# Retiming of the B1 and B2 weight preparation and of the hgB constant around the boundary between the A and B passes

A Trainium2 kernel in Tile, reviewed for correctness before it was run.

## The reference

~~~python
import math
import jax, jax.numpy as jnp
from jax import lax
import numpy as np
D_MODEL = 1024
BATCH = 1
SEQ = 2048
DEPTH = 1
DEC_BATCH = 8
DEC_SEQ = 1
PAST_LEN = 2048
PAGE_SIZE = 128
D_A = 512
HD_A = 64
H_A = D_A // HD_A
KV_A = 2
G_A = H_A // KV_A
WINDOW = 128
N_BUCKETS = 32
MAX_DIST = 128
D_B = 512
H_B = 8
DH_B = D_B // H_B
CHUNK_B = 128
D_C = 512
H_C = 4
DK_TOT = D_C // 2
DK_C = DK_TOT // H_C
DV_C = D_C // H_C
GLA_RANK = 16
GLA_TAU = 16.0
GLA_CHUNK = 64
D_MIX = D_A + D_B + D_C
EPS = 1e-6
NEG = -1e30
SPLITS = [D_A, KV_A * HD_A, KV_A * HD_A, D_A,
          D_B, D_B, D_B,
          DK_TOT, DK_TOT, D_C, D_C, GLA_RANK]
D_IN = sum(SPLITS)
kernel_name = "hymba_swa_gmlp_gla_step"
def rmsnorm(x, g):
    xf = x.astype(jnp.float32)
    y = xf * lax.rsqrt(jnp.mean(xf * xf, axis=-1, keepdims=True) + EPS)
    return (y * g.astype(jnp.float32)).astype(x.dtype)
def t5_bucket(dist):
    n = np.maximum(dist, 0)
    max_exact = N_BUCKETS // 2
    large = max_exact + (np.log(np.maximum(n, 1) / max_exact) / np.log(MAX_DIST / max_exact)
                         * (N_BUCKETS - max_exact)).astype(np.int32)
    large = np.minimum(large, N_BUCKETS - 1)
    return np.where(n < max_exact, n, large).astype(np.int32)
def rel_bias_lookup(rel_bias, dist):
    b = jnp.take(rel_bias.astype(jnp.float32), jnp.asarray(t5_bucket(dist)), axis=0)
    return jnp.moveaxis(b, -1, 0).reshape(KV_A, G_A, *dist.shape)
def attend_sinks(q, k, v, bias, mask, sink):
    logits = jnp.einsum('...qkgd,...skd->...kgqs', q, k).astype(jnp.float32) * (HD_A ** -0.5)
    logits = jnp.where(mask, logits + bias, NEG)
    s = sink.astype(jnp.float32).reshape(KV_A, G_A)[:, :, None]
    lse = jnp.logaddexp(jax.nn.logsumexp(logits, axis=-1), s)
    p = jnp.exp(logits - lse[..., None])
    return jnp.einsum('...kgqs,...skd->...qkgd', p.astype(v.dtype), v)
def swa_prompt(q, k, v, rel_bias, sink):
    B, S = q.shape[:2]
    nb = S // WINDOW
    qb = q.reshape(B, nb, WINDOW, KV_A, G_A, HD_A)
    pad = ((0, 0), (WINDOW, 0), (0, 0), (0, 0))
    kb = jnp.pad(k, pad).reshape(B, nb + 1, WINDOW, KV_A, HD_A)
    vb = jnp.pad(v, pad).reshape(B, nb + 1, WINDOW, KV_A, HD_A)
    keys = jnp.concatenate([kb[:, :-1], kb[:, 1:]], axis=2)
    vals = jnp.concatenate([vb[:, :-1], vb[:, 1:]], axis=2)
    i = np.arange(WINDOW)[:, None]
    j = np.arange(2 * WINDOW)[None, :]
    dist = i + WINDOW - j
    band = (dist >= 0) & (dist < WINDOW)
    kpos = np.arange(nb)[:, None, None] * WINDOW + j[None] - WINDOW
    mask = (band[None] & (kpos >= 0))[:, None, None]
    o = attend_sinks(qb, keys, vals, rel_bias_lookup(rel_bias, dist), mask, sink)
    return o.reshape(B, S, D_A)
def swa_sample(q, k, v, buf_k, buf_v, rel_bias, sink):
    Bd, T = q.shape[:2]
    Wb = buf_k.shape[1]
    keys = jnp.concatenate([buf_k.astype(k.dtype), k], axis=1)
    vals = jnp.concatenate([buf_v.astype(v.dtype), v], axis=1)
    dist = np.arange(T)[:, None] + Wb - np.arange(Wb + T)[None, :]
    mask = (dist >= 0) & (dist < WINDOW)
    o = attend_sinks(q.reshape(Bd, T, KV_A, G_A, HD_A), keys, vals,
                     rel_bias_lookup(rel_bias, dist), mask, sink)
    return o.reshape(Bd, T, D_A), keys[:, T:], vals[:, T:]
def chunk_mlp(u, v_raw, w_s, b_s, ln_g, ln_b):
    B, T = u.shape[:2]
    L = CHUNK_B if T % CHUNK_B == 0 else T
    nc = T // L
    vf = v_raw.astype(jnp.float32)
    mu = jnp.mean(vf, axis=-1, keepdims=True)
    var = jnp.mean(jnp.square(vf - mu), axis=-1, keepdims=True)
    vn = (vf - mu) * lax.rsqrt(var + EPS) * ln_g.astype(jnp.float32) + ln_b.astype(jnp.float32)
    wm = jnp.where(np.tril(np.ones((L, L), bool)), w_s[:, :L, :L].astype(jnp.float32), 0.0)
    mix = jnp.einsum('hij,bcjhd->bcihd', wm, vn.reshape(B, nc, L, H_B, DH_B))
    mix = mix + b_s[:, :L].astype(jnp.float32).T[:, :, None]
    out = u.astype(jnp.float32) * mix.reshape(B, T, D_B)
    return out.astype(u.dtype), vn.astype(u.dtype)
def gla(q, k, v, log_a, s0):
    B, T = q.shape[:2]
    L = math.gcd(T, GLA_CHUNK)
    nc = T // L
    f = lambda t, d: t.astype(jnp.float32).reshape(B, nc, L, H_C, d)
    q = f(q, DK_C) * (DK_C ** -0.5)
    k = f(k, DK_C)
    v = f(v, DV_C)
    b = jnp.cumsum(f(log_a, DK_C), axis=2)
    q_dec = q * jnp.exp(b)
    k_inv = k * jnp.exp(-b)
    causal = np.tril(np.ones((L, L), bool))
    att = jnp.where(causal, jnp.einsum('bnqhd,bnshd->bnhqs', q_dec, k_inv), 0.0)
    o = jnp.einsum('bnhqs,bnshv->bnqhv', att, v)
    b_last = b[:, :, -1]
    k_dec = k * jnp.exp(b_last[:, :, None] - b)
    dS = jnp.einsum('bnshd,bnshv->bnhdv', k_dec, v)
    def step(S, xs):
        a, d = xs
        return a[..., None] * S + d, S
    S_fin, S_prev = lax.scan(step, s0.astype(jnp.float32),
                             (jnp.moveaxis(jnp.exp(b_last), 1, 0), jnp.moveaxis(dS, 1, 0)))
    o = o + jnp.einsum('bnqhd,nbhdv->bnqhv', q_dec, S_prev)
    return o.reshape(B, T, H_C, DV_C), S_fin
def layer(x, g_norm, w_in_l, w_out_l, sink_l, sw_l, sb_l, ln_g_l, ln_b_l, wup_l, bup_l, gn_l,
          rel_bias, buf_k, buf_v, s0):
    B, T = x.shape[:2]
    h = rmsnorm(x, g_norm)
    proj = h @ w_in_l
    offs = [int(o) for o in np.cumsum(SPLITS)[:-1]]
    (qa, ka, va, ga, ub, vb, gb, qc, kc, vc, gc, lr) = jnp.split(proj, offs, axis=-1)
    ka = ka.reshape(B, T, KV_A, HD_A)
    va = va.reshape(B, T, KV_A, HD_A)
    if buf_k is None:
        ya = swa_prompt(qa, ka, va, rel_bias, sink_l)
        wb = min(WINDOW, T)
        new_k, new_v = ka[:, T - wb:], va[:, T - wb:]
    else:
        ya, new_k, new_v = swa_sample(qa, ka, va, buf_k, buf_v, rel_bias, sink_l)
    yb, v_rows = chunk_mlp(ub, vb, sw_l, sb_l, ln_g_l, ln_b_l)
    log_a = jax.nn.log_sigmoid((lr @ wup_l + bup_l).astype(jnp.float32)) / GLA_TAU
    oc, S_fin = gla(qc, kc, vc, log_a, s0)
    oc = oc * lax.rsqrt(jnp.mean(oc * oc, axis=-1, keepdims=True) + EPS)
    yc = (oc * gn_l.astype(jnp.float32).reshape(H_C, DV_C)).reshape(B, T, D_C).astype(x.dtype)
    y = jnp.concatenate([ya * jax.nn.silu(ga), yb * jax.nn.silu(gb), yc * jax.nn.silu(gc)], axis=-1)
    x = x + (y @ w_out_l).astype(x.dtype)
    return x, new_k, new_v, S_fin.astype(x.dtype), v_rows
def setup_inputs(seed: int = 0) -> dict:
    key = jax.random.key(seed)
    ks = jax.random.split(key, 20)
    nrm = lambda k, shape, s: jax.random.normal(k, shape, jnp.float32) * s
    wb = min(WINDOW, PAST_LEN)
    return {
        "x_prompt": nrm(ks[0], (BATCH, SEQ, D_MODEL), 1.0),
        "x_sample": nrm(ks[1], (DEC_BATCH, DEC_SEQ, D_MODEL), 1.0),
        "state_swa_k": nrm(ks[2], (DEPTH, DEC_BATCH, wb, KV_A, HD_A), 1.0),
        "state_swa_v": nrm(ks[3], (DEPTH, DEC_BATCH, wb, KV_A, HD_A), 1.0),
        "state_gla": nrm(ks[4], (DEPTH, DEC_BATCH, H_C, DK_C, DV_C), 0.5),
        "rel_bias": nrm(ks[5], (N_BUCKETS, H_A), 0.5),
        "norm_g": 1.0 + nrm(ks[6], (DEPTH, D_MODEL), 0.01),
        "w_in": nrm(ks[7], (DEPTH, D_MODEL, D_IN), D_MODEL ** -0.5),
        "sinks": nrm(ks[8], (DEPTH, H_A), 0.5),
        "spatial_w": nrm(ks[9], (DEPTH, H_B, CHUNK_B, CHUNK_B), 0.5 * CHUNK_B ** -0.5),
        "spatial_b": 1.0 + nrm(ks[10], (DEPTH, H_B, CHUNK_B), 0.01),
        "chunk_ln_g": 1.0 + nrm(ks[11], (DEPTH, D_B), 0.01),
        "chunk_ln_b": nrm(ks[12], (DEPTH, D_B), 0.01),
        "gla_w_up": nrm(ks[13], (DEPTH, GLA_RANK, DK_TOT), GLA_RANK ** -0.5),
        "gla_b_up": nrm(ks[14], (DEPTH, DK_TOT), 0.1),
        "gla_norm_g": 1.0 + nrm(ks[15], (DEPTH, D_C), 0.01),
        "w_out": nrm(ks[16], (DEPTH, D_MIX, D_MODEL), 0.5 * D_MIX ** -0.5),
        "final_norm_g": 1.0 + nrm(ks[17], (D_MODEL,), 0.01),
    }
def reference(x_prompt, x_sample, state_swa_k, state_swa_v, state_gla, rel_bias, norm_g, w_in, sinks,
              spatial_w, spatial_b, chunk_ln_g, chunk_ln_b, gla_w_up, gla_b_up, gla_norm_g, w_out,
              final_norm_g):
    xp, xs = x_prompt, x_sample
    s0_prompt = jnp.zeros((xp.shape[0], H_C, DK_C, DV_C), jnp.float32)
    kp_l, vp_l, sp_l, ks_l, vs_l, ss_l, cv_l = [], [], [], [], [], [], []
    for l in range(DEPTH):
        w = (norm_g[l], w_in[l], w_out[l], sinks[l], spatial_w[l], spatial_b[l], chunk_ln_g[l],
             chunk_ln_b[l], gla_w_up[l], gla_b_up[l], gla_norm_g[l], rel_bias)
        xp, kp, vp, sp, _ = layer(xp, *w, None, None, s0_prompt)
        xs, k_s, v_s, s_s, cv = layer(xs, *w, state_swa_k[l], state_swa_v[l], state_gla[l])
        kp_l.append(kp); vp_l.append(vp); sp_l.append(sp)
        ks_l.append(k_s); vs_l.append(v_s); ss_l.append(s_s); cv_l.append(cv)
    y_prompt = rmsnorm(xp, final_norm_g)
    y_sample = rmsnorm(xs, final_norm_g)
    return (y_prompt, y_sample, jnp.stack(kp_l), jnp.stack(vp_l), jnp.stack(sp_l),
            jnp.stack(ks_l), jnp.stack(vs_l), jnp.stack(ss_l), jnp.stack(cv_l))
_first_inputs = setup_inputs
def setup_inputs(seed=0):
    import zlib
    import numpy as np
    out = dict(_first_inputs(seed))
    spreads = {}
    factors = {}
    for name, (base, spread) in spreads.items():
        noise = np.random.default_rng([zlib.crc32(name.encode()), seed]).standard_normal(out[name].shape)
        drawn = base * np.exp(spread * noise) if base else spread * noise
        out[name] = __import__('jax').numpy.asarray(drawn.astype(out[name].dtype))
    for name, factor in factors.items():
        out[name] = (out[name] * factor).astype(out[name].dtype)
    return out
_narrow_inputs = setup_inputs
def setup_inputs(seed=0):
    out = dict(_narrow_inputs(seed))
    wider = {'rel_bias': 5.22,
     'norm_g': 4.22,
     'sinks': 12.0,
     'spatial_b': 12.0,
     'chunk_ln_g': 6.11,
     'chunk_ln_b': 6.46,
     'gla_norm_g': 12.0,
     'final_norm_g': 6.47}
    for name, times in wider.items():
        mean = out[name].mean()
        out[name] = (mean + times * (out[name] - mean)).astype(out[name].dtype)
    return out
_drawn_inputs = setup_inputs
def setup_inputs(seed=0):
    import zlib
    import numpy as np
    out = dict(_drawn_inputs(seed))
    spreads = {}
    factors = {'sinks': 3.231, 'spatial_b': 2.815, 'gla_norm_g': 2.68}
    for name, (base, spread) in spreads.items():
        noise = np.random.default_rng([zlib.crc32(name.encode()), seed]).standard_normal(out[name].shape)
        drawn = base * np.exp(spread * noise) if base else spread * noise
        out[name] = __import__('jax').numpy.asarray(drawn.astype(out[name].dtype))
    for name, factor in factors.items():
        out[name] = (out[name] * factor).astype(out[name].dtype)
    return out
~~~

## The kernel before

This version passed the check below.

Parts that the change does not touch are left out, as marked.

~~~python
import bisect
import math
from contextlib import ExitStack
import concourse.bass as bass
import concourse.tile as tile
from concourse import mybir
from concourse._compat import with_exitstack
from concourse.masks import make_identity
F32 = mybir.dt.float32
F16 = mybir.dt.float16
BF16 = mybir.dt.bfloat16
I32 = mybir.dt.int32
U32 = mybir.dt.uint32
AF = mybir.ActivationFunctionType
ALU = mybir.AluOpType
AX = mybir.AxisListType
PSUM = bass.MemoryType.PSUM
DRAM = bass.MemoryType.DRAM
SEQ = 2048
NB = 8
DM = 1024
DMIX = 1536
EPS = 1e-6
NCH = 8
CT = SEQ // NCH
NTILE = SEQ // 128
QS = 2.0 ** -15
PBIAS = 14.0 * math.log(2.0)
ETAB = 384
OFF = {}
# ... lines 31 to 35 left out
DIN = _o
@with_exitstack
def hybrid_step_kernel(ctx: ExitStack, tc: tile.TileContext, I, O):
    nc = tc.nc
    V, S, G, PE, SP = nc.vector, nc.scalar, nc.gpsimd, nc.tensor, nc.sync
    cst = ctx.enter_context(tc.tile_pool(name="cst", bufs=1))
    sm = ctx.enter_context(tc.tile_pool(name="sm", bufs=4))
    hp_ = ctx.enter_context(tc.tile_pool(name="hT", bufs=8))
    sl_ = ctx.enter_context(tc.tile_pool(name="slot", bufs=4))
    one = ctx.enter_context(tc.tile_pool(name="one", bufs=1))
    wk = ctx.enter_context(tc.tile_pool(name="wk", bufs=2))
    psp = ctx.enter_context(tc.tile_pool(name="psp", bufs=4, space=PSUM))
    psm = ctx.enter_context(tc.tile_pool(name="psm", bufs=4, space=PSUM))
    dr = ctx.enter_context(tc.tile_pool(name="dr", bufs=1, space=DRAM))
    cnt = [0]
    ONE = ("sinkc", "selc", "sw0", "sla", "slx", "sqd", "ski", "spr")
    TWO = ()
    VTB = 7
    FLD = 2.0
    MA0, MAD, MAS, MAP = 17, 6.5, 2.5, 21
    HT0, HTD, HTL = 22, 11, 18
    WB = {"pha": 1, "phb": 1, "yy": 6}
# ... lines 58 to 60 left out
    def small(shape, dt=F32, tag=None):
# ... lines 62 to 64 left out
        return sm.tile(shape, dt, tag=tag or f"sm{w}", name=nm("sm"), bufs=1 if tag in ONE else 2 if tag in TWO else 8 if w <= 16 else 4)
    def pbank():
        return psp.tile([128, 512], F32, tag="pp", name=nm("pp"))
    def mbank():
        return psm.tile([128, 512], F32, tag="mx", name=nm("mx"))
    def hbuf(shape, dt):
        return hp_.tile(shape, dt, tag="hT", name=nm("hb"))
    def slot(shape, dt):
        return sl_.tile(shape, dt, tag="slot", name=nm("sl"))
    def w4(tag, shape, dt=F32):
        return wk.tile(shape, dt, tag=tag, name=nm(tag), bufs=WB.get(tag, 2))
    y_d = dr.tile([SEQ + NB, DMIX], F32, name="y_d")
    e_d = dr.tile([8, ETAB], F32, name="e_d")
    hs_d = dr.tile([16, DM], F16, name="hs_d")
    ys_d = dr.tile([16, DMIX], F16, name="ys_d")
    sp_d = dr.tile([NB, DIN], F32, name="sp_d")
    sq_d = dr.tile([DIN // 16 + 8, 128 * 16], F32, name="sq_d")
# ... lines 82 to 85 left out
    ident = cst.tile([128, 128], F32, name="ident")
    ones = cst.tile([128, 128], F32, name="ones")
    upm = cst.tile([128, 128], F32, name="upm")
    gcol = cst.tile([128, 8], F32, name="gcol")
    gmax2 = cst.tile([128, 1], F32, name="gmax2")
    sinkb = cst.tile([128, 8], F32, name="sinkb")
    hs = cst.tile([128, 8, 32], F16, name="hs")
    selg = cst.tile([128, 8], F32, name="selg")
    LR = cst.tile([128, NTILE, 16], F32, name="LR")
    invs = cst.tile([128, 16], F32, name="invs")
    scal = cst.tile([128, 16], F32, name="scal")
    bup = cst.tile([128, 2], F32, name="bup")
    CHB = {1: 10, 2: 3, 4: 4}
    def chain(p, n):
        t = sm.tile([p, 8 * n], F32, tag=f"ch{n}", name=nm("ch"), bufs=CHB[n])
        return [t[:, i * n:(i + 1) * n] for i in range(8)]
    def rsqrt(ch, n):
        v, vh, y, b = ch[0], ch[1], ch[2], ch[3]
        V.tensor_scalar(out=vh, in0=v, scalar1=-0.5, scalar2=None, op0=ALU.mult)
        V.tensor_scalar(out=y.bitcast(I32), in0=v.bitcast(I32), scalar1=1, scalar2=None, op0=ALU.logical_shift_right)
        V.tensor_scalar(out=y.bitcast(I32), in0=y.bitcast(I32), scalar1=-1.0, scalar2=float(0x5F3759DF),
                        op0=ALU.mult, op1=ALU.add)
# ... lines 108 to 115 left out
    def pow2_scale(ch, base_inv, s_out, inv_out):
        T, e = ch[0].bitcast(I32), ch[1].bitcast(I32)
        V.tensor_scalar(out=e, in0=T, scalar1=24, scalar2=None, op0=ALU.logical_shift_right)
        si, ii = ch[2].bitcast(I32), ch[3].bitcast(I32)
        V.tensor_scalar(out=si, in0=e, scalar1=-1.0, scalar2=205.0, op0=ALU.mult, op1=ALU.add)
        V.tensor_scalar(out=ii, in0=e, scalar1=1.0, scalar2=float(base_inv), op0=ALU.mult, op1=ALU.add)
        V.tensor_scalar(out=s_out.bitcast(I32), in0=si, scalar1=23, scalar2=None, op0=ALU.logical_shift_left)
        V.tensor_scalar(out=inv_out.bitcast(I32), in0=ii, scalar1=23, scalar2=None, op0=ALU.logical_shift_left)
    SL = {}
    LOADP = {}
    INVI = {}
    def prep_slice(name, idx, cols, stage, dst, nload=1):
        n = sum(w for _, w in cols)
        inv = invs[:, idx:idx + 1]
        INVI[name] = inv
        st = {}
        def load_part(a, b):
# ... lines 133 to 154 left out
        def sq2():
# ... lines 156 to 163 left out
            gs = sm.tile([128, 8], F32, tag="gs", name=nm("gs"), bufs=3)
            V.tensor_scalar(out=gs, in0=gcol, scalar1=s, scalar2=None, op0=ALU.mult)
            st["gs"] = gs
        def split(a, b):
# ... lines 168 to 176 left out
            return f
        LOADP[name] = [(lambda a=a: load_part(a, a + 2)) for a in range(0, 8, 2)]
        return [load, sq, sq2, split(0, 4), split(4, 8)]
    def stage_h(n):
# ... lines 181 to 187 left out
    def dst_slot(n):
        return lambda: slot([128, 2, 8, n], F16)
    def dst_one(n):
        return lambda: one.tile([128, 2, 8, n], F16, tag="s1", name=nm("s1"))
# ... lines 192 to 219 left out
    def hs_prep():
# ... lines 221 to 226 left out
        h16 = sm.tile([128, 8, 16], F16, tag="h16", name="h16", bufs=1)
# ... lines 228 to 232 left out
    EV = []
# ... lines 234 to 241 left out
    COST = {"unit_va": 24 * 144, "unit_k": 24 * CT, "unit_q": 24 * CT, "unit_qkc": 24 * CT, "unit_f": 36 * 512}
    PASSES = ((0, 0), (0, 1), (1, 0))
# ... lines 244 to 264 left out
    scolA = cst.tile([128, 4, 8], F32, name="scolA")
    scolC = cst.tile([128, 4, 8], F32, name="scolC")
    slr = cst.tile([16, 8], F32, name="slr")
    def four_way(ps, n, lhs, ws):
        for i, w in enumerate(ws):
            g = 32 * (i % 4)
            PE.matmul(ps[g:g + 32, :n], lhs(i), w, start=(i < 4), stop=(i >= len(ws) - 4))
    def sample_proj(name, n, outs, keep=None):
        w = SL[name]
        inv = INVI[name]
        m = n % 128
        ps = mbank()
        four_way(ps, min(n, 512), lambda i: hs[:, i // 2, :], [w[:, i % 2, i // 2, 0:n] for i in range(16)])
        part = w4("yy", [128, 512])
        S.activation(out=part[:, :n], in_=ps[:, :n], func=AF.Copy, scale=inv)
        def columns():
            p2 = mbank()
            cols = range(n // 128) if keep is not None else ()
            todo = [(p2[:, ct * 8:ct * 8 + 8], part[:, ct * 128:(ct + 1) * 128]) for ct in cols]
            if m:
                todo.append((p2[:m, 32:40], part[:, n - m:n]))
            for o, a in todo:
                tc.keep_in_program_order(PE.matmul(o, a, selg, start=True, stop=True))
            if keep is not None:
                V.tensor_copy(out=keep.rearrange("p a b -> p (a b)"), in_=p2[:, 0:32])
            if m:
                V.tensor_copy(out=slr, in_=p2[:m, 32:40])
        if keep is not None or m:
            at(now[0] + 6, columns)
        if outs:
# ... lines 295 to 307 left out
    BM = {}
# ... lines 309 to 324 left out
    def lc_load():
# ... lines 326 to 328 left out
        relx = sm.tile([33, 8], F32, tag="relx", name="relx", bufs=1)
# ... lines 330 to 336 left out
    def lc_bias():
# ... lines 338 to 342 left out
        BM["t"] = one.tile([128, 8, 256], F32, tag="bm", name="BM")
# ... lines 344 to 360 left out
    cB = scal[:, 3:4]
    hgB = scal[:, 4:5]
    cq = scal[:, 5:6]
    hgC = scal[:, 6:7]
    def consts_A0():
        V.tensor_scalar(out=cS, in0=INVI["A0"], scalar1=INVI["A1"], scalar2=0.125 / (QS * QS), op0=ALU.mult, op1=ALU.mult)
        V.reciprocal(out=rS, in_=cS)
    def consts_A():
        V.tensor_scalar(out=hgA, in0=INVI["A2"], scalar1=0.5, scalar2=None, op0=ALU.mult)
        V.tensor_scalar(out=cA, in0=hgA, scalar1=INVI["A1"], scalar2=1.0 / QS, op0=ALU.mult, op1=ALU.mult)
    Qt, Kt, Vt, Gt = {}, {}, {}, {}
    def unit_k(c):
        def f():
# ... lines 374 to 387 left out
            if c == NCH - 1:
                kf = sm.tile([128, 128], F32, tag="kf", name="kf", bufs=1)
                V.tensor_scalar(out=kf, in0=ps[:, CT - 128:CT], scalar1=INVI["A1"], scalar2=None, op0=ALU.mult)
                def turn():
                    p2 = mbank()
# ... lines 393 to 398 left out
    def unit_va(c, j):
        def f():
            t = 2 * c + j
            ps = mm_tok("A1", 128, 144, c, j)
            vt = sm.tile([128, 2, 2, 64], F16, tag="vt", name=nm("vt"), bufs=VTB)
# ... lines 404 to 406 left out
            V.scalar_tensor_tensor(out=vt[:, :, 1, :], in0=pv, scalar=QS, in1=vt[:, :, 0, :],
                                   op0=ALU.mult, op1=ALU.subtract)
            V.tensor_scalar(out=LR[:, t, :], in0=ps[:, 128:144], scalar1=INVI["A1"], scalar2=None, op0=ALU.mult)
            if t == NTILE - 1:
                vo = small([128, 128])
                V.tensor_scalar(out=vo, in0=ps[:, 0:128], scalar1=INVI["A1"], scalar2=None, op0=ALU.mult)
                SP.dma_start(out=O["swa_v_prompt"][0, 0].rearrange("s k d -> s (k d)"), in_=vo)
        return f
# ... lines 415 to 437 left out
    def a_scores(n, hb):
        def f():
            c, j = divmod(n, 2)
            W = 256 if n else 128
            ko = j * 128 + (256 - W)
            L = w4("Lp", [128, 4, W])
# ... lines 444 to 459 left out
    def a_soft(n, hb):
        def f():
            L = ast[n, hb]["L"]
# ... lines 463 to 484 left out
    def a_split(n, hb):
        def f():
            st = ast[n, hb]
            L = st["L"]
            W = 256 if n else 128
            P = [w4("pha", [128, 4, W], F16), w4("phb", [128, 4, W], F16)]
# ... lines 491 to 494 left out
            if hb == 0:
                rc = sm.tile([128, 8], F32, tag="rc", name=nm("rc"), bufs=3)
# ... lines 497 to 499 left out
            V.reciprocal(out=r, in_=den2)
            V.tensor_scalar(out=rc[:, 4 * hb:4 * hb + 4], in0=r, scalar1=cA, scalar2=None, op0=ALU.mult)
            nt = 4 * (W // 128)
            PT = w4("pt", [128, 2, nt, 128], F16)
# ... lines 504 to 507 left out
    def a_pv(n, hb):
        def f():
# ... lines 510 to 512 left out
            PT = ast[n, hb]["PT"]
# ... lines 514 to 532 left out
    def consts_B():
        t = one.tile([128, 2048], F32, tag="bm", name="phB")
# ... lines 535 to 537 left out
        wsT["bs"] = sm.tile([128, 8], F32, tag="bs", name="bs", bufs=1)
# ... lines 539 to 558 left out
    def unit_vb(c, j):
        def f():
            ps = mm_tok("B0", 0, 512, c, j)
            if j == 0:
                vf[c] = w4("kk", [128, 2, 512])
            S.activation(out=vf[c][:, j, :], in_=ps, func=AF.Copy, scale=INVI["B0"])
        return f
    def unit_ub(c, j):
# ... lines 567 to 571 left out
    def ln_stats(src, p, nt):
# ... lines 573 to 577 left out
        ch = chain(p, nt)
        V.tensor_scalar(out=ch[0], in0=mv[:, :, 1], scalar1=EPS, scalar2=None, op0=ALU.add)
        r = rsqrt(ch, nt)
        nmr = ch[4]
# ... lines 582 to 621 left out
    Bm = cst.tile([128, 2, 16], F32, name="Bm")
    Bl = cst.tile([128, 2, 16], F32, name="Bl")
    Fs = cst.tile([128, 2, 16], F32, name="Fs")
    c0 = {}
    wup = []
    def load_wup():
        for hp in range(2):
            t = sm.tile([16, 128], F32, tag="vt", name=nm("wup"), bufs=VTB)
# ... lines 630 to 639 left out
        wst = sm.tile([96, 256], BF16, tag="vt", name="wst", bufs=VTB)
# ... lines 641 to 643 left out
        idb = sm.tile([128, 128], BF16, tag="vt", name="idb", bufs=VTB)
        gl["idb"] = idb
        V.tensor_copy(out=idb, in_=ident)
    def c0_up(g):
        def f():
# ... lines 649 to 668 left out
            for hp in range(2):
                ps = mbank()
                PE.matmul(ps, gl["wst"][:, hp * 128:(hp + 1) * 128], lrT, start=True, stop=True)
                V.tensor_scalar(out=bh[g][hp], in0=ps, scalar1=bup[:, hp:hp + 1], scalar2=None, op0=ALU.add)
        return f
    def c0_exp(g):
# ... lines 675 to 699 left out
    def alloc_C():
        s1f = one.tile([128, 2176], F32, tag="s1", name="s1c")
# ... lines 702 to 705 left out
    def consts_C():
        t = one.tile([128, 2048], F32, tag="bm", name="phC")
# ... lines 708 to 713 left out
        S.activation(out=Fs, in_=Fs, func=AF.Exp, scale=1.0 / 16.0)
        V.tensor_scalar(out=cq, in0=INVI["C0"], scalar1=0.125, scalar2=None, op0=ALU.mult)
    Et, QKc, vC = {}, {}, {}
    def c_exp(c):
# ... lines 718 to 726 left out
    def unit_qkc(c, w, hp):
        def f():
            ps = mm_col("C0", w * 256 + hp * 128, 128, c)
            if w == 0 and hp == 0:
                QKc[c] = w4("qk", [128, 2, 2, CT])
            V.scalar_tensor_tensor(out=QKc[c][:, w, hp, :], in0=ps[:, :CT], scalar=cq if w == 0 else INVI["C0"],
                                   in1=Et[c][:, w, hp, :], op0=ALU.mult, op1=ALU.mult)
        return f
    def unit_vc(c, j):
        def f():
            ps = mm_tok("C1", 0, 512, c, j)
            if j == 0:
                vC[c] = w4("Lp", [128, 2, 512])
            S.activation(out=vC[c][:, j, :], in_=ps, func=AF.Copy, scale=INVI["C1"])
        return f
    def unit_gc(c, j):
# ... lines 743 to 831 left out
    wos = cst.tile([128, 2], F32, name="wos")
    fin = {}
    def wo_sum(i):
        def f():
            st = slot([128, 4, DM], F32)
            SP.dma_start(out=st, in_=w_out[i * 512:(i + 1) * 512, :].rearrange("(k p) n -> p k n", p=128))
            if i == 0:
                fin["acc"] = sm.tile([128, 3], F32, tag="woacc", name="woacc", bufs=1)
# ... lines 840 to 866 left out
    FT = {}
    def f_load(t):
        def f():
            F = slot([128, 4096], F32)
# ... lines 871 to 885 left out
    def f_prep(t):
        def f():
            d = FT[t]
            d["inv"] = sm.tile([128, 1], F32, tag="finv", name=nm("finv"), bufs=4)
# ... lines 890 to 976 left out
    def sA_soft():
# ... lines 978 to 981 left out
        L = small([64, 128])
# ... lines 983 to 987 left out
        nb = small([64, 1])
        V.tensor_scalar(out=nb, in0=m2, scalar1=-1.0, scalar2=None, op0=ALU.mult)
        den, es = small([64, 1]), small([64, 1])
        S.activation(out=L, in_=L, func=AF.Exp, bias=nb, accum_out=den)
# ... lines 992 to 995 left out
        P = small([64, 128])
        V.tensor_scalar(out=P, in0=L, scalar1=r, scalar2=None, op0=ALU.mult)
        sa["P"] = P
    def sA_pv():
# ... lines 1000 to 1007 left out
        o1, o2 = small([64, 64]), small([64, 64])
        V.tensor_scalar(out=o1, in0=ps2[:64, 0:64], scalar1=sa["sel"][:, 0:1], scalar2=None, op0=ALU.mult)
        V.scalar_tensor_tensor(out=o2, in0=ps2[:64, 64:128], scalar=sa["sel"][:, 1:2], in1=o1, op0=ALU.mult, op1=ALU.add)
        th = small([64, 64])
# ... lines 1012 to 1044 left out
    def sC_la():
        ea = cst.tile([128, 2, 8], F32, name="sea")
# ... lines 1047 to 1051 left out
        for hp in range(2):
            V.tensor_scalar(out=xx[:, hp, :], in0=ps[:, hp * 8:hp * 8 + 8], scalar1=bup[:, hp:hp + 1], scalar2=None,
                            op0=ALU.add)
        S.activation(out=l, in_=xx, func=AF.Abs)
# ... lines 1056 to 1058 left out
        S.activation(out=sc["l"], in_=sc["l"], func=AF.Ln, bias=1.0)
    def sC_exp():
        l, xx, ea = sc["l"], sc["x"], sc["ea"]
        V.scalar_tensor_tensor(out=l, in0=xx, scalar=0.0, in1=l, op0=ALU.min, op1=ALU.subtract)
        S.activation(out=ea, in_=l, func=AF.Exp, scale=1.0 / 16.0)
        ei = cst.tile([128, 2, 8], F32, name="sei")
        S.activation(out=ei, in_=l, func=AF.Exp, scale=-1.0 / 16.0)
        sc["ei"] = ei
    def sC_load():
        sc["S"], sc["v"] = hbuf([128, 8, 2, 128], F32), hbuf([128, 8, 2, 128], F32)
        for e in range(2):
            for a in range(2):
                SP.dma_start(out=sc["S"][e * 64:e * 64 + 64, :, a, :],
                             in_=I["state_gla"][0, :, 2 * a + e].rearrange("t d v -> d t v"))
                SP.dma_start(out=sc["v"][e * 64:e * 64 + 64, :, a, :],
                             in_=bass.AP(tensor=sp_d.tensor, offset=OFF["vc"] + (2 * a + e) * 128,
                                         ap=[[0, 64], [DIN, 8], [1, 128]]))
        vr, gr = small([32, 128]), small([32, 128])
        gnr = small([32, 128])
        sc["vr"], sc["gr"], sc["gn"] = vr, gr, gnr
        SP.dma_start(out=vr, in_=bass.AP(tensor=sp_d.tensor, offset=OFF["vc"], ap=[[DIN, 8], [128, 4], [1, 128]]))
        SP.dma_start(out=gr, in_=bass.AP(tensor=sp_d.tensor, offset=OFF["gc"], ap=[[DIN, 8], [128, 4], [1, 128]]))
        SP.dma_start(out=gnr, in_=bass.AP(tensor=I["gla_norm_g"].tensor, offset=0, ap=[[0, 8], [128, 4], [1, 128]]))
    def sC_mix():
        q, k = scolC[:, 0:2, :], scolC[:, 2:4, :]
        qd = small([128, 2, 8], tag="sqd")
        V.scalar_tensor_tensor(out=qd, in0=q, scalar=0.125, in1=sc["ea"], op0=ALU.mult, op1=ALU.mult)
        ki = small([128, 2, 8], tag="ski")
        V.tensor_tensor(out=ki, in0=k, in1=sc["ei"], op=ALU.mult)
        pr = small([128, 2, 8], tag="spr")
        V.tensor_tensor(out=pr, in0=qd, in1=ki, op=ALU.mult)
        pads = hbuf([128, 2, 8 * 68], F32)
        G.memset(pads, 0.0)
        for i, src in ((0, qd), (1, pr)):
            pv = pads[:, i, :].rearrange("p (t c) -> p t c", c=68)
            for e in range(2):
                for hp in range(2):
                    o = hp * 34 + e
                    V.tensor_copy(out=pv[e * 64:e * 64 + 64, :, o], in_=src[e * 64:e * 64 + 64, hp, :])
        ps, pa = mbank(), mbank()
        for t in range(8):
            for hp in range(2):
                i = t * 2 + hp
                PE.matmul(ps[:32, 0:128], pads[:, 0, i * 32:(i + 1) * 32], sc["S"][:, t, hp, :],
                          start=(i == 0), stop=(i == 15))
        for i in range(16):
            PE.matmul(pa[:32, 0:1], pads[:, 1, i * 32:(i + 1) * 32], ones[:, 0:1], start=(i == 0), stop=(i == 15))
        at = small([32, 1])
        V.tensor_copy(out=at, in_=pa[:32, 0:1])
        o = small([32, 128])
        V.scalar_tensor_tensor(out=o, in0=sc["vr"], scalar=at, in1=ps[:32, 0:128], op0=ALU.mult, op1=ALU.add)
        sq = small([32, 128])
        ch = chain(32, 1)
        S.activation(out=sq, in_=o, func=AF.Square, accum_out=ch[4])
        V.tensor_scalar(out=ch[0], in0=ch[4], scalar1=1.0 / 128.0, scalar2=EPS, op0=ALU.mult, op1=ALU.add)
        r = rsqrt(ch, 1)
        y = small([32, 128])
        V.scalar_tensor_tensor(out=y, in0=o, scalar=r, in1=sc["gn"], op0=ALU.mult, op1=ALU.mult)
        th = small([32, 128])
        S.activation(out=th, in_=sc["gr"], func=AF.Tanh, scale=0.5)
        V.scalar_tensor_tensor(out=th, in0=th, scalar=1.0, in1=sc["gr"], op0=ALU.add, op1=ALU.mult)
        y2 = small([32, 128])
        V.scalar_tensor_tensor(out=y2, in0=y, scalar=0.5, in1=th, op0=ALU.mult, op1=ALU.mult)
        SP.dma_start(out=bass.AP(tensor=y_d.tensor, offset=SEQ * DMIX + 1024, ap=[[DMIX, 8], [128, 4], [1, 128]]), in_=y2)
    def sC_state():
        k = scolC[:, 2:4, :]
        for hp in range(2):
            eb = sc["ea"][:, hp, :].unsqueeze(2).to_broadcast([128, 8, 128])
            kb = k[:, hp, :].unsqueeze(2).to_broadcast([128, 8, 128])
            V.tensor_tensor(out=sc["S"][:, :, hp, :], in0=sc["S"][:, :, hp, :], in1=eb, op=ALU.mult)
            V.tensor_tensor(out=sc["v"][:, :, hp, :], in0=sc["v"][:, :, hp, :], in1=kb, op=ALU.mult)
            V.tensor_tensor(out=sc["S"][:, :, hp, :], in0=sc["S"][:, :, hp, :], in1=sc["v"][:, :, hp, :], op=ALU.add)
        for e in range(2):
            for a in range(2):
                SP.dma_start(out=O["gla_state_sample"][0, :, 2 * a + e].rearrange("t d v -> d t v"),
                             in_=sc["S"][e * 64:e * 64 + 64, :, a, :])
    def sF_prep():
        F = slot([128, 4096], F32)
        d = {"y": F[:NB, 0:1536], "x": F[:NB, 1536:2560],
             "h": F[:NB, 2560:4096].bitcast(F16).rearrange("p (a b) -> p a b", a=2)}
        sc["F"] = d
        SP.dma_start(out=d["y"], in_=y_d[SEQ:SEQ + NB, :])
        SP.dma_start(out=d["x"], in_=xs)
        d["inv"] = sm.tile([NB, 1], F32, tag="sfinv", name="sfinv", bufs=1)
        y_split(d, NB, d["inv"])
        for hl in range(2):
            SP.dma_start(out=ys_d[hl * 8:(hl + 1) * 8, :], in_=d["h"][:, hl, :])
        yT = sm.tile([128, 12, 16], F16, tag="ysT", name="ysT", bufs=1)
        SP.dma_start_transpose(out=yT, in_=ys_d)
        d["yT"] = sm.tile([128, 12, 32], F16, tag="ysP", name="ysP", bufs=1)
        G.memset(d["yT"], 0.0)
        G.tensor_copy(out=d["yT"][:, :, 0:16], in_=yT)
    def sF_unit():
        d = sc["F"]
        for half in range(2):
            cs = slice(half * 512, half * 512 + 512)
            ps = mbank()
            four_way(ps, 512, lambda i: d["yT"][:, i // 2, :],
                     [wo[i // 4][:, i % 2, (i // 2) % 2, cs] for i in range(24)])
            part = w4("yy", [128, 512])
            S.copy(part, ps)
            p2 = mbank()
            PE.matmul(p2[:8, :], selg, part, start=True, stop=True)
            V.scalar_tensor_tensor(out=d["x"][:, cs], in0=p2[:8, :], scalar=d["inv"], in1=d["x"][:, cs],
                                   op0=ALU.mult, op1=ALU.add)
        final_norm(d["x"], O["y_sample"].rearrange("b t d -> (b t) d"), d["y"][:, 0:1024], NB)
    def weave(units, side):
        total = sum(COST.get(u.__qualname__.split(".")[2], 24 * 512) for u in units) / 2400.0
        for i, fs in enumerate(side):
            at(now[0] + (i + 1) * total / len(side) - 1e-3, *fs)
        for u in units:
            u()
    def merge(*seqs):
        n = max((len(s) for s in seqs), default=0)
        out = [[] for _ in range(n)]
        for s in seqs:
            for i, fs in enumerate(s):
                out[i * n // len(s)] += fs
        return out
    def spread(steps, at, total):
        out = [[] for _ in range(total)]
        for s, i in zip(steps, at):
            out[min(i, total - 1)].append(s)
        return out
    if True:
        prA1 = prep_slice("A1", 0, [(OFF["ka"], 256), (OFF["lr"], 16)], stage_h(272), dst_one(272))
        prA0 = prep_slice("A0", 1, [(OFF["qa"], 512)], stage_h(512), dst_slot(512))
        prA2 = prep_slice("A2", 2, [(OFF["ga"], 512)], stage_h(512), dst_slot(512))
        x_load(0)
        startup_consts()
        x_load(1)
        prA1[0]()
        LOADP["A0"][0]()
        h_tile(0)
        prA1[1]()
        prA1[2]()
        h_tile(1)
        prA1[3]()
        prA1[4]()
        LOADP["A0"][1]()
        for f in LOADP["A0"][2:]:
            f()
        x_load(2)
        x_load(3)
        prA2[0]()
        lc_load()
        for f in prA0[1:]:
            f()
        consts_A0()
        prB = [prep_slice(f"B{i}", 3 + i, [(OFF[n], 512)], stage_slot(512), dst_slot(512))
               for i, n in enumerate(("vb", "gb", "ub"))]
        prC = [prep_slice(f"C{i}", 6 + i, [(OFF[n], 512)], stage_slot(512), dst_slot(512))
               for i, n in enumerate(("qc", "vc", "gc"))]
        def hp_steps(c):
            if c >= NCH:
                return []
            a, b = 2 * c, 2 * c + 1
            nx = [(lambda t=t: x_load(t)) for t in (a + 4, b + 4) if t < NTILE]
            return [[lambda: h_tile(a)], nx[:1], [], [lambda: h_tile(b)], nx[1:]]
        def unitsA(c):
            return [unit_va(c, 0), unit_va(c, 1), unit_k(c)] + [unit_q(c, i) for i in range(4)]
        def gatesA(c):
            return [unit_gate("A2", hgA, c, 0), unit_gate("A2", hgA, c, 1)]
        TQ, TG, TC = 15.68, 20.48, 25.92
        tg = [TQ * 2 + 5.12 * (n + 1) for n in range(4)]
        for n in range(4, NTILE):
            tg.append(2 * TQ + TG + TC * (n // 2 - 2) + TQ + 5.12 * (n % 2 + 1))
        TB = tg[-1]
        for m in range(32):
            n, hb = m // 2, m % 2
            t0 = MA0 + MAD * m
            at(t0, a_scores(n, hb))
            at(t0 + MAS, a_soft(n, hb), a_exp(n, hb, 0))
            at(t0 + 2 * MAS, a_exp(n, hb, 1))
            at(t0 + 3 * MAS, a_split(n, hb))
            at(max(t0 + MAP, tg[n] + 0.5 + hb), a_pv(n, hb))
        at(1.0, lambda: h_tile(2))
        at(2.0, lc_bias)
        at(3.0, lambda: h_tile(3))
        at(7.0, lc_bm(0))
        at(9.0, lc_bm(1))
        for t in range(4, NTILE):
            at(HT0 + HTD * (t - 4) - HTL, lambda t=t: x_load(t))
            at(HT0 + HTD * (t - 4), lambda t=t: h_tile(t))
        at(HT0 + HTD * 12, hs_prep)
        at(11.0, prA2[1])
        at(14.0, prA2[2], prA2[3])
        at(18.0, prA2[4], consts_A)
        tb = HT0 + HTD * 12 + 4
        for f, d in zip(LOADP["B0"] + prB[0][1:], (0, 3, 6, 9, 12, 20, 21.5, 24)):
            at(tb + d, f)
        tb += 24
        for i, f in enumerate(LOADP["B1"]):
            at(tb + 3 * i, f)
        tb = TB - 12
        for f, d in zip(prB[1][1:], (0, 8, 9.5, 11)):
            at(tb + d, f)
        ts = 2 * TQ + TG + 4 * TC + 18
        at(ts, lambda: sample_proj("A1", 272, [(0, 256, OFF["ka"])]))
        at(ts + 8, lambda: sample_proj("A0", 512, [], keep=scolA))
        at(ts + 16, lambda: sample_proj("A2", 512, [(0, 512, OFF["ga"])]))
        at(TB - 3, prB[2][0])
        for u in unitsA(0) + unitsA(1) + gatesA(0) + gatesA(1):
            u()
        for c in range(2, NCH):
            for u in unitsA(c) + gatesA(c):
                u()
        for c in range(NCH):
            units = [unit_vb(c, 0), unit_vb(c, 1), unit_gate("B1", hgB, c, 0), unit_gate("B1", hgB, c, 1),
                     unit_ub(c, 0), unit_ub(c, 1)]
            extra = []
            if c == 0:
                for f, d in zip(prB[2][1:], (0, 9, 10.5, 12)):
                    at(now[0] + d, f)
                V.tensor_scalar(out=hgB, in0=INVI["B1"], scalar1=0.5, scalar2=None, op0=ALU.mult)
                side = [[]] * 11 + [[lambda: V.tensor_scalar(out=cB, in0=hgB, scalar1=INVI["B2"], scalar2=None, op0=ALU.mult),
                                     consts_B]]
            else:
                side = mixB(c - 1)
            if c == 1:
                extra = spread([consts_B2, sA_load, sA_kT], [0, 1, 4], 6)
            if c == 2:
                extra = spread([sA_soft, sA_pv,
                                lambda: sample_proj("B0", 512, [(0, 512, OFF["vb"])]),
                                lambda: sample_proj("B1", 512, [(0, 512, OFF["gb"])]),
                                lambda: sample_proj("B2", 512, [(0, 512, OFF["ub"])])], [0, 2, 3, 4, 5], 6)
            if c == 3:
                extra = spread([sB], [2], 6)
            if c == 4:
                extra = spread([load_wup, alloc_C, c0_up(0), c0_up(1), c0_exp(0), c0_exp(1), c0_ln((0, 1)), c0_scan(0), c0_scan(1)],
                               [0, 0, 0, 1, 2, 3, 4, 5, 5], 6)
            if c == 5:
                extra = spread([c0_up(2), c0_up(3), c0_exp(2), c0_exp(3), sC_la, c0_ln((2, 3)), sC_ln, c0_scan(2),
                                c0_scan(3), sC_exp],
                               [0, 1, 2, 2, 3, 4, 4, 5, 5, 5], 6)
            if c == 6:
                extra = spread([prC[0][0]], [3], 6)
            if c == 7:
                extra = spread(prC[0][1:] + [prC[1][0]], [1, 2, 3, 4, 4], 6)
            weave(units, merge(side, extra) or [[]])
        for c in range(NCH):
            if c == 0:
                for s in mixB(NCH - 1):
                    for f in s:
                        f()
                consts_C()
                c_exp(0)()
            units = [unit_qkc(c, 0, 0), unit_qkc(c, 0, 1), unit_qkc(c, 1, 0), unit_qkc(c, 1, 1),
                     unit_vc(c, 0), unit_vc(c, 1), unit_gc(c, 0), unit_gc(c, 1)]
            side = []
            extra = []
            if c == 0:
                def hgc():
                    V.tensor_scalar(out=hgC, in0=INVI["C2"], scalar1=0.5, scalar2=None, op0=ALU.mult)
                extra = spread(prC[1][1:] + prC[2][0:3] + [hgc] + prC[2][3:], [0, 0, 0, 1, 1, 3, 3, 3, 4, 4], 8)
            else:
                side = mixC(c - 1)
            if c + 1 < NCH:
                extra = merge(extra, spread([c_exp(c + 1)], [7], 8))
            if c == 1:
                extra = merge(extra, spread([
                    lambda: sample_proj("C0", 512, [], keep=scolC),
                    lambda: sample_proj("C1", 512, [(0, 512, OFF["vc"])]),
                    lambda: sample_proj("C2", 512, [(0, 512, OFF["gc"])])], [1, 4, 6], 8))
            if c == 2:
                extra = merge(extra, spread([sC_load], [1], 8))
            if c == 3:
                extra = merge(extra, spread([sC_mix, sC_state], [0, 2], 8))
            if c in (1, 2, 3):
                extra = merge(extra, spread([wo_sum(c - 1)], [3], 8))
            if c in (4, 5, 6):
                i = c - 4
                extra = merge(extra, spread([wo_load(i), wo_split(i, 0), wo_split(i, 1)], [0, 5, 6], 8))
            if c == 7:
                extra = merge(extra, spread([f_load(0), f_prep(0), f_load(1)], [0, 3, 6], 8))
            weave(units, merge(side, extra) or [[]])
        side = mixC(NCH - 1)
        fin_consts()
        for t in range(NTILE):
            if t + 1 < NTILE and t:
                f_prep(t + 1)()
            if t + 2 < NTILE:
                at(now[0] + FLD, f_load(t + 2))
            ex = []
            if t == 0:
                ex = side + [[f_prep(1)]]
            if t == 2:
                ex = [[sF_prep]]
            if t == 4:
                ex = [[sF_unit]]
            weave([unit_f(t, 0), unit_f(t, 1)], ex or [[]])
_INS = ['x_prompt', 'x_sample', 'state_swa_k', 'state_swa_v', 'state_gla', 'rel_bias', 'norm_g', 'w_in', 'sinks',
        'spatial_w', 'spatial_b', 'chunk_ln_g', 'chunk_ln_b', 'gla_w_up', 'gla_b_up', 'gla_norm_g', 'w_out',
        'final_norm_g']
_OUTS = [('y_prompt', (1, 2048, 1024)), ('y_sample', (8, 1, 1024)), ('swa_k_prompt', (1, 1, 128, 2, 64)),
         ('swa_v_prompt', (1, 1, 128, 2, 64)), ('gla_state_prompt', (1, 1, 4, 64, 128)),
         ('swa_k_sample', (1, 8, 128, 2, 64)), ('swa_v_sample', (1, 8, 128, 2, 64)),
         ('gla_state_sample', (1, 8, 4, 64, 128)), ('chunk_v_sample', (1, 8, 1, 512))]
def _consts():
    import numpy as np
    n = np.arange(ETAB)
    dist = 255 - n
    d = np.maximum(dist, 0)
    me = 16
    large = me + (np.log(np.maximum(d, 1) / me) / np.log(128 / me) * (32 - me)).astype(np.int32)
    large = np.minimum(large, 31)
    bucket = np.where(d < me, d, large).astype(np.int32)
    ok = (dist >= 0) & (dist < 128)
    oh = np.zeros((33, ETAB), np.float32)
    oh[bucket[ok], n[ok]] = 1.0
    oh[32, ~ok] = -1e30
    up = np.triu(np.ones((128, 128), np.float32))
    flip = np.ascontiguousarray(np.eye(128, dtype=np.float32)[::-1])
    sel = np.zeros((64, 2), np.float32)
    h = np.arange(64) % 8
    sel[h < 4, 0] = 1.0
    sel[h >= 4, 1] = 1.0
    return {"c_oh": oh, "c_up": up, "c_flip": flip, "c_sel": sel}
def kernel(**inputs):
    import numpy as np
    import concourse.bacc as bacc
    from concourse.bass_utils import run_bass_kernel_spmd
    nc = bacc.Bacc("TRN2", target_bir_lowering=False, num_devices=1)
    arrays, I, O = {}, {}, {}
    src = {name: np.ascontiguousarray(inputs[name]) for name in _INS}
    src.update(_consts())
    for name, a in src.items():
        arrays[f"in_{name}_dram"] = a
        I[name] = nc.dram_tensor(f"in_{name}_dram", a.shape, mybir.dt.from_np(a.dtype), kind="ExternalInput").ap()
    for i, (name, shape) in enumerate(_OUTS):
        O[name] = nc.dram_tensor(f"out_{i}_dram", shape, F32, kind="ExternalOutput").ap()
    with tile.TileContext(nc) as tc:
        hybrid_step_kernel(tc, I, O)
    r = run_bass_kernel_spmd(nc, [arrays], core_ids=[0])
    return tuple(r.results[0][f"out_{i}_dram"] for i in range(len(_OUTS)))
~~~

## The change

The change moves the scale computation and the two split steps of weight slice B1 from the last microseconds of the A passes to just after them, when slice A2 has been read for the last time and its slot is free. The `hgB` constant becomes a timed event placed just behind the step that produces `INVI["B1"]`. The last three B2 steps move back by three microseconds. The arithmetic is unchanged; the aim is to keep the elementwise engines from waiting for a slot at the boundary.

~~~diff
--- before.py
+++ after.py
@@ -1250,10 +1250,11 @@
         tb += 24
         for i, f in enumerate(LOADP["B1"]):
             at(tb + 3 * i, f)
         tb = TB - 12
-        for f, d in zip(prB[1][1:], (0, 8, 9.5, 11)):
+        for f, d in zip(prB[1][1:], (0, 12, 13.5, 15)):
             at(tb + d, f)
+        at(tb + 12.2, lambda: V.tensor_scalar(out=hgB, in0=INVI["B1"], scalar1=0.5, scalar2=None, op0=ALU.mult))
         ts = 2 * TQ + TG + 4 * TC + 18
         at(ts, lambda: sample_proj("A1", 272, [(0, 256, OFF["ka"])]))
         at(ts + 8, lambda: sample_proj("A0", 512, [], keep=scolA))
         at(ts + 16, lambda: sample_proj("A2", 512, [(0, 512, OFF["ga"])]))
@@ -1267,11 +1268,10 @@
             units = [unit_vb(c, 0), unit_vb(c, 1), unit_gate("B1", hgB, c, 0), unit_gate("B1", hgB, c, 1),
                      unit_ub(c, 0), unit_ub(c, 1)]
             extra = []
             if c == 0:
-                for f, d in zip(prB[2][1:], (0, 9, 10.5, 12)):
+                for f, d in zip(prB[2][1:], (0, 12, 13.5, 15)):
                     at(now[0] + d, f)
-                V.tensor_scalar(out=hgB, in0=INVI["B1"], scalar1=0.5, scalar2=None, op0=ALU.mult)
                 side = [[]] * 11 + [[lambda: V.tensor_scalar(out=cB, in0=hgB, scalar1=INVI["B2"], scalar2=None, op0=ALU.mult),
                                      consts_B]]
             else:
                 side = mixB(c - 1)
~~~

## The check

The check is the build for the chip, then a run in the instruction-level simulator with its race detector on. The run must end, and the outputs must be finite and agree with the reference within bounds. The ways it can end:

A. it passes
B. a data race: two accesses to the same memory (SBUF, PSUM or DRAM) that nothing orders, a PSUM bank conflict among them
C. a semaphore race: a wait that different increments can meet, or an increment or clear that is not ordered with a wait and can change what the wait sees
D. deadlock or hang: instructions wait on each other for ever, whether the build finds the cycle, the simulator stops, or the run times out
E. NaN or inf turns up in an output or on the way
F. wrong values: finite, but they differ from the reference by more than the check allows
G. a read of memory that was never written or still holds another tile's data, or an access out of bounds
H. the build refuses the kernel: no space, an operand or instruction that the hardware rules do not allow, or a check of the builder such as low-precision accumulation
I. the chip stops the program with an error

## The review, before the run

The change only alters when blocks of instructions are emitted. The risks are an event that fires after its consumer, a slot cycle in the four-buffer `slot` pool, and small tiles held for longer.

**Clock.** `unitsA` costs 2·1.44 + 2.56 + 4·2.56 = 15.68, which is `TQ`. Two gates cost 10.24 per chunk. Phase A therefore ends at 2·15.68 + 20.48 + 6·25.92 = 207.36. `TB = tg[-1]` is 3·15.68 + 20.48 + 5·25.92 + 10.24 = 207.36, the same instant.

**B1 weights against their first reader.** With `tb = TB - 12`, the steps now fall at TB-12 (`sq`), TB (`sq2`), TB+1.5 and TB+3 (splits). The first B1 reader is `unit_gate("B1", hgB, 0, 0)`, after two `unit_vb` units of 5.12, so at TB+10.24. `SL["B1"]` and its writes precede the matmuls in program order, with 7 µs to spare.

**hgB.** The writer is now `at(tb + 12.2, ...)`, behind `sq2` at `tb + 12`, which fills `INVI["B1"]`. The gates read it from TB+10.24. `cB` reads it at TB+30.72. The lambda resolves `INVI["B1"]`, which `prep_slice` set long before. Leaving the old immediate `V.tensor_scalar` in place would have risked emitting it before `sq2`, but the diff removes it. The Trainium skill's VectorE page warns that a same-engine read of a fresh per-partition scalar needs a semaphore. The framework tracks that dependency, and program order is right.

**B2 weights.** The steps fall at TB, TB+12, TB+13.5 and TB+15. `unit_ub(0, 0)` starts at TB+20.48. `cB` reads `INVI["B2"]` at TB+30.72. Both are safe.

**Slots (four).** Near TB-12 they hold A0, A2, B0's result and B1's stage.
- The last A0 reader is `unit_q(7, 3)`, ending at 197.12. `sample_proj("A0")` is earlier, at 181.52. If B1's result is first written in its split, the B2 stage, loaded at TB-3, can take A0's slot.
- A2's last read is at 207.36. If B1's result is first written in its split, it takes A2's slot without a wait.
- B1's stage is released after the split at TB+3. B2's result can take it at TB+13.5.
- If B1's result is instead first written in `sq` or `sq2`, the same four tiles are involved. At worst B2's `sq` waits for B1's splits. Those splits need nothing from B2, and ready work may pass a blocked write, so there is no cycle.

**Least trusted place.** B2's `sq` at `now[0] + 0` and B1's `sq2` at `tb + 12` now fall together, and rounding decides their order. State is per slice: `st` is a fresh dictionary in each `prep_slice` and `invs` has a column per slice. `gs` has three buffers, for B0 (finished), B1 and B2. If the hidden bodies use `chain(128, 1)`, its tag has ten buffers. Either order is valid. Equal times are not new: `x_load(6)` and `a_soft(0, 1)` already share 26.0.

**Longer holds.** B1's `sq` results live 12 µs instead of 8, and B2's 12 instead of 9. The extra B1 window adds `a_exp` for m=28 at 204, `a_scores` for m=29 at 205.5, `a_split` for m=28 at 206.5 and `a_pv` for m=26 at 207. The extra B2 window holds `a_exp` at 217 and `a_scores` at 218.5. Small tags up to width 16 have eight buffers, so exhaustion is unlikely, though the bodies of `sq` and `sq2` are not shown.

**PSUM and events.** Any matmul in `sq2` would use its own `mbank`, as it did when it fired among gate matmuls. Events do run in phase B: `a_pv` for m=30 was already due at 233.

**Numerics and shapes.** No operand, dtype, scale or access pattern changes, so the outputs should match the previous version.

Chances: A 0.92, B 0.01, C 0.005, D 0.03, E 0.005, F 0.01, G 0.01, H 0.005, I 0.005.

Forecast: A

## The result

The version passed the check. It also gave the right result on a Trainium2 chip.

## An earlier try

An earlier version of this change read memory that it had not written, or went out of bounds:

~~~text
RuntimeError: Attempt to read data for sbuf tensor invs_96 (id: 15) accessed memory that's uninitialized
~~~

From that version to this one:

~~~diff
--- before.py
+++ after.py
@@ -1247,36 +1247,36 @@
         tb = HT0 + HTD * 12 + 4
         for f, d in zip(LOADP["B0"] + prB[0][1:], (0, 3, 6, 9, 12, 20, 21.5, 24)):
             at(tb + d, f)
         tb += 24
         for i, f in enumerate(LOADP["B1"]):
             at(tb + 3 * i, f)
         tb = TB - 12
         for f, d in zip(prB[1][1:], (0, 12, 13.5, 15)):
             at(tb + d, f)
+        at(tb + 12.2, lambda: V.tensor_scalar(out=hgB, in0=INVI["B1"], scalar1=0.5, scalar2=None, op0=ALU.mult))
         ts = 2 * TQ + TG + 4 * TC + 18
         at(ts, lambda: sample_proj("A1", 272, [(0, 256, OFF["ka"])]))
         at(ts + 8, lambda: sample_proj("A0", 512, [], keep=scolA))
         at(ts + 16, lambda: sample_proj("A2", 512, [(0, 512, OFF["ga"])]))
         at(TB - 3, prB[2][0])
         for u in unitsA(0) + unitsA(1) + gatesA(0) + gatesA(1):
             u()
         for c in range(2, NCH):
             for u in unitsA(c) + gatesA(c):
                 u()
         for c in range(NCH):
             units = [unit_vb(c, 0), unit_vb(c, 1), unit_gate("B1", hgB, c, 0), unit_gate("B1", hgB, c, 1),
                      unit_ub(c, 0), unit_ub(c, 1)]
             extra = []
             if c == 0:
                 for f, d in zip(prB[2][1:], (0, 12, 13.5, 15)):
                     at(now[0] + d, f)
-                V.tensor_scalar(out=hgB, in0=INVI["B1"], scalar1=0.5, scalar2=None, op0=ALU.mult)
                 side = [[]] * 11 + [[lambda: V.tensor_scalar(out=cB, in0=hgB, scalar1=INVI["B2"], scalar2=None, op0=ALU.mult),
                                      consts_B]]
             else:
                 side = mixB(c - 1)
             if c == 1:
                 extra = spread([consts_B2, sA_load, sA_kT], [0, 1, 4], 6)
             if c == 2:
                 extra = spread([sA_soft, sA_pv,
                                 lambda: sample_proj("B0", 512, [(0, 512, OFF["vb"])]),
~~~

## Which parts matter

Each of these was run through the same check:

- the change without its part at lines 1254 to 1256 (from `for f, d in zip(prB[1][1:], (0, 8, 9.5, 11)):`) of the kernel before: read memory that it had not written, or went out of bounds ("RuntimeError: Attempt to read data for sbuf tensor scal_97 (id: 16) accessed memory that's uninitialized")
- the change without its part at lines 1271 to 1273 (from `for f, d in zip(prB[2][1:], (0, 9, 10.5, 12)):`) of the kernel before: read memory that it had not written, or went out of bounds ("RuntimeError: Attempt to read data for sbuf tensor invs_96 (id: 15) accessed memory that's uninitialized")

## Why

The weight steps are unchanged. What changed is the order in which the code emits the B1 and B2 preparation and the small operation that computes `hgB`. Two orderings decide the outcome: `hgB` after the step that fills `INVI["B1"]`, and `hgB` before its first reader.

**The scale column and hgB.** `prep_slice` runs `INVI[name] = inv`, where `inv` is a column of `invs`. The Python name is therefore valid long before the column holds anything. The first review takes `sq2`, whose body is left out, as the step that fills it.

In the kernel before, `sq2` was due at `tb + 8`, which is TB-4. The immediate `V.tensor_scalar(out=hgB, in0=INVI["B1"], ...)` was emitted in trip c = 0 of the B loop. By the costs the A units end at 207.36, which is also TB. The immediate thus had a 4 µs lead.

The change moves `sq2` to `tb + 12`, which is TB itself. The lead falls to zero, and nothing printed forces an event due at that instant out before a statement that runs at once. A read emitted ahead of its writer has no producer to wait for, so automatic dependency tracking cannot repair the order.

The passing version removes the immediate and writes `at(tb + 12.2, lambda: V.tensor_scalar(out=hgB, in0=INVI["B1"], ...))`. The read is now an event due 0.2 µs after the fill.

**What the runs decide.** Three runs bear on this.
- The earlier try had the later B1 and B2 offsets but kept the immediate. It stopped on `invs_96`, "accessed memory that's uninitialized".
- The change without its second part has the new event but keeps the immediate. It stopped on `invs_96` as well. Adding a correct write later does not rescue an early one that reads an unfilled column.
- The change without its first part has neither the event nor the immediate, so no printed line writes `hgB`. It stopped on `scal_97`, the tensor of which `hgB = scal[:, 4:5]` is a column. The message names the tensor and not the column, but `hgB` is the column left without a writer.

So the removal and the event are both needed.

**hgB before its readers.** The event is due at TB+0.2. Two `unit_vb` units of 5.12 µs come before the first B1 gate, so that gate starts at TB+10.24. The `cB` operation is woven in at about TB+30.72. An event placed after the first gate would leave `hgB` unwritten there (not run).

**B1 and B2 weights.** B1's last split is due at TB+3, ahead of the gate at TB+10.24. B2's last split is due at TB+15, ahead of `unit_ub(0, 0)` at TB+20.48. `INVI["B2"]` is due by TB+12, before `cB` reads it. The pass agrees with these counts.

**Slots.** The slice results made by `dst_slot` share four `slot` buffers, and, by the review's account, so do the B stages; the later B1 splits then hold B1's stage longer. The passing run shows that this order builds and ends without a deadlock. The bodies of the split steps are left out, so which release frees which slot is not established.

**Not settled.** No run has the new B1 times and the single `hgB` event with the old B2 times, so whether B2 had to move is unknown. By the counts the old B2 times also precede their readers. No timing figure is given, so no gain in speed is shown. The code of `at` is left out. That an event due at TB comes out after the immediate is inferred from the two `invs_96` failures.

## On a chip

The version also gave the right result on a Trainium2 chip, so no functional question stays open for the case that was run. The Trainium skill's VectorE page warns that, without a semaphore, a per-partition scalar can be read stale by the next operation on the same engine. Nothing shown says whether the simulator would expose that, but the chip result shows no sign of it here.

## The review in hindsight

The forecast was right. The deciding step was in the paragraph on `hgB`: "Leaving the old immediate `V.tensor_scalar` in place would have risked emitting it before `sq2`, but the diff removes it." The earlier try and the run that kept the immediate both stopped on `invs_96`, as that sentence predicts. The counts to the first gate (TB+10.24) and to `cB` were also correct.

One thing could have been sharper. The place named as deserving least trust was the tie between B2's `sq` and B1's `sq2`, where either order is valid. The place that did break in the two neighbouring versions that kept the immediate was the tie between B1's `sq2` at TB and the `hgB` read, a tie the reviewed version no longer has. The review had the numbers for this: an old lead of 4 µs, cut to zero by the move and restored to 0.2 µs by the event. It did not set them side by side. The remark that `prep_slice` set `INVI["B1"]` long before is true of the Python name only; the column's contents depend on the later fill.

## What to carry to other kernels

When steps are moved later in a schedule that mixes timed events with statements run at once, list every reader of what the moved steps write and recompute each lead. Treat a lead that drops to zero as a fault until something is seen to order the two. A dictionary entry or tile view that exists early says nothing about whether its bytes have been written. When such a reader becomes an event, remove the old statement in the same change, since the runs with only one of those two edits both read uninitialized memory.
